# A change to a kernel

A Trainium2 kernel in Tile. Each change is traced through the code before it is run; then its result is given, and at the end why.

## The inputs

From the reference program:

~~~python
D_MODEL = 1024
BATCH = 1
SEQ = 1024
DEPTH = 2
DEC_BATCH = 1
DEC_SEQ = 32
PAST_LEN = 1024
CHUNK = 64
N_EVEN = (DEPTH + 1) // 2
N_ODD = DEPTH // 2
POOL_GROUPS = 4
POOL_WINDOWS = (2, 4, 8, 16)
POOL_WIDTH = D_MODEL // 2
POOL_GROUP_DIM = POOL_WIDTH // POOL_GROUPS
POOL_HIST = max(POOL_WINDOWS) - 1
ATT_WIDTH = D_MODEL // 2
ATT_HEADS = 8
ATT_HEAD_DIM = ATT_WIDTH // ATT_HEADS
LEFT_CHUNKS = 8
BAND = LEFT_CHUNKS * CHUNK
REL_CLIP = 128
ML_WIDTH = D_MODEL
ML_HEADS = 4
ML_HEAD_DIM = ML_WIDTH // ML_HEADS
EVEN_IN = 2 * POOL_WIDTH + 4 * ATT_WIDTH
ODD_IN = 5 * ML_WIDTH + 2 * ML_HEADS
RMS_EPS = 1e-6
LN_EPS = 1e-6
kernel_name = "chunk_pool_band_mlstm_stream"
_drawn_inputs = setup_inputs
def setup_inputs(seed: int = 0) -> dict:
    key = jax.random.key(seed)
    ks = jax.random.split(key, 20)
    nrm = jax.random.normal
    f32 = jnp.float32
    cache_rows = min(BAND, PAST_LEN)
    b_i = 0.1 * nrm(ks[16], (N_ODD, ML_HEADS), f32)
    b_f = jnp.linspace(3.0, 6.0, ML_HEADS, dtype=f32)[None, :] + 0.1 * nrm(ks[17], (N_ODD, ML_HEADS), f32)
    return {
        "x_prompt": nrm(ks[0], (BATCH, SEQ, D_MODEL), f32),
        "x_sample": nrm(ks[1], (DEC_BATCH, DEC_SEQ, D_MODEL), f32),
        "cache_pool": nrm(ks[2], (N_EVEN, DEC_BATCH, POOL_HIST, POOL_WIDTH), f32),
        "cache_k": nrm(ks[3], (N_EVEN, DEC_BATCH, cache_rows, ATT_HEADS, ATT_HEAD_DIM), f32),
        "cache_v": nrm(ks[4], (N_EVEN, DEC_BATCH, cache_rows, ATT_HEADS, ATT_HEAD_DIM), f32),
        "state_C": 0.05 * nrm(ks[5], (N_ODD, DEC_BATCH, ML_HEADS, ML_HEAD_DIM, ML_HEAD_DIM), f32),
        "state_n": 0.5 * jnp.abs(nrm(ks[6], (N_ODD, DEC_BATCH, ML_HEADS, ML_HEAD_DIM), f32)),
        "state_m": nrm(ks[7], (N_ODD, DEC_BATCH, ML_HEADS), f32),
        "norm_pre": 1.0 + 0.05 * nrm(ks[8], (DEPTH, D_MODEL), f32),
        "norm_post": 1.0 + 0.05 * nrm(ks[9], (DEPTH, D_MODEL), f32),
        "w_in_even": nrm(ks[10], (N_EVEN, D_MODEL, EVEN_IN), f32) * D_MODEL ** -0.5,
        "w_pool_mix": nrm(ks[11], (N_EVEN, POOL_GROUPS, POOL_GROUP_DIM, POOL_GROUP_DIM), f32) * POOL_GROUP_DIM ** -0.5,
        "pool_scale": 1.0 + 0.1 * nrm(ks[12], (N_EVEN, POOL_WIDTH), f32),
        "rel_bias": 0.5 * nrm(ks[13], (N_EVEN, ATT_HEADS, 2 * REL_CLIP + 1), f32),
        "w_out_even": nrm(ks[14], (N_EVEN, POOL_WIDTH + ATT_WIDTH, D_MODEL), f32) * (POOL_WIDTH + ATT_WIDTH) ** -0.5,
        "w_in_odd": nrm(ks[15], (N_ODD, D_MODEL, ODD_IN), f32) * D_MODEL ** -0.5,
        "b_gate_odd": jnp.concatenate([b_i, b_f], axis=-1),
        "mlstm_norm": 1.0 + 0.05 * nrm(ks[18], (N_ODD, ML_WIDTH), f32),
        "w_out_odd": nrm(ks[19], (N_ODD, ML_WIDTH, D_MODEL), f32) * ML_WIDTH ** -0.5,
    }
def setup_inputs(seed=0):
    import zlib
    import numpy as np
    out = dict(_drawn_inputs(seed))
    spreads = {}
    factors = {}
    for name, (base, spread) in spreads.items():
        noise = np.random.default_rng([zlib.crc32(name.encode()), seed]).standard_normal(out[name].shape)
        drawn = base * np.exp(spread * noise) if base else spread * noise
        out[name] = __import__('jax').numpy.asarray(drawn.astype(out[name].dtype))
    for name, factor in factors.items():
        out[name] = (out[name] * factor).astype(out[name].dtype)
    return out
~~~

## The kernel

This version passes the check below. Parts that the changes do not touch are left out, as marked.

~~~python
from contextlib import nullcontext
import concourse.bass as bass
import concourse.tile as tile
from concourse import bass_isa, mybir
from concourse.masks import make_identity
F32 = mybir.dt.float32
F32R = mybir.dt.float32r
AF = mybir.ActivationFunctionType
ALU = mybir.AluOpType
PSUM = bass.MemoryType.PSUM
DRAM = bass.MemoryType.DRAM
SEQ = 1024
DEC = 32
T = SEQ + DEC
GR = [(0, 384), (384, 384), (768, 288)]
NEG = -3.0e38
NPAIR = 4
NH1 = 4
NCH = 9
VW = 258
PLAN = ((("v", 1), ("q", 1), ("u", 3), ("gp", 3)), (("v", 2), ("q", 2), ("u", 2)), (("v", 3), ("q", 3), ("gp", 2)),
        (("u", 1), ("gp", 1), ("u", 0), ("gp", 0)))
def clen(c):
    return 128 if c < 8 else DEC
class Net:
# ... lines 26 to 59 left out
    def load_w(self, src, keep=None, eng=None, parts=False):
# ... lines 61 to 64 left out
        elif keep is None:
            wh = self.wp.tile([128, 8, 128], F32R, name="wh")
# ... lines 67 to 72 left out
            wr = self.wp.tile([128, 4, 128], F32, name="wr", bufs=2)
            self.wdma = nc.sync.dma_start(out=wr, in_=src[:, k]).ins
            nc.scalar.copy(out=wh[:, k], in_=wr)
            eng.tensor_tensor(out=wl[:, k], in0=wr, in1=wh[:, k].bitcast(F32), op=ALU.subtract)
        if parts:
            return (wh, wl), [lambda: part(0), lambda: part(1)]
        part(0)
        part(1)
        return wh, wl
    def mm3(self, p, w, x, ks, first, last):
        nc = self.nc
        wh, wl = w
        xh, xl = x
        for i, k in enumerate(ks):
            nc.tensor.matmul(out=p, lhsT=wh[:, k], rhs=xh[:, k], start=first and i == 0, stop=False)
            nc.tensor.matmul(out=p, lhsT=wh[:, k], rhs=xl[:, k], start=False, stop=False)
            nc.tensor.matmul(out=p, lhsT=wl[:, k], rhs=xh[:, k], start=False, stop=last and i == len(ks) - 1)
    def dense(self, w, xs, evac, groups=(0, 1, 2), pool=None):
        for gi in groups:
            s, n = GR[gi]
# ... lines 93 to 108 stand in the diff
                self.fills.pop(0)()
    def fill_all(self):
        self.fill(len(self.fills))
    def new_x(self, gi):
        n = GR[gi][1]
        xh = self.xp.tile([128, 8, n], F32R, name=f"xh{gi}")
        xl = self.xp.tile([128, 8, n], F32R, name=f"xl{gi}")
        return xh, xl
    def rnorm(self, acc, n, out, col=None, pool=None):
        self.nc.scalar.copy(out=out, in_=self.rnorm_p([acc], n, col, pool))
    def rnorm_p(self, accs, n, col=None, pool=None):
        nc = self.nc
        p = self.pn.tile([128, 512], F32, name="pm") if pool is None else pool.tile([128, 512], F32, name="pv")
        nf, rem = n // 128, n % 128
        nq = nf + (rem > 0)
        for c in range(nq):
            L = min(128, n - 128 * c)
            for i, acc in enumerate(accs):
# ... lines 127 to 129 left out
        y = self.tp.tile([128, 4], F32, name="rn_b", bufs=2) if col is None else col
# ... lines 131 to 148 left out
    def sumsq(self, acc, src, n, first, eng=None, nm="sqt"):
        nc = self.nc
        if first:
# ... lines 152 to 156 left out
    def split_x(self, x, k, src, g, eng=None, heng=None):
# ... lines 158 to 160 left out
        if g is None:
            nc.scalar.copy(out=xh[:, k], in_=src)
            eng.tensor_tensor(out=xl[:, k], in0=src, in1=xh[:, k].bitcast(F32), op=ALU.subtract)
        else:
            if heng is None:
# ... lines 166 to 170 left out
    def raw_x0(self, gi):
        s, n = GR[gi]
        xv = self.io["x"].rearrange("(k p) t -> p k t", p=128)
        if gi == 0:
            bufs = [self.lp.tile([128, 1280], F32, name="st", bufs=4) for _ in range(4)]
# ... lines 176 to 179 left out
        else:
            t = self.la.tile([128, 2, T], F32, name="qT", bufs=1)
# ... lines 182 to 205 left out
    def plain(self, dst):
        def ev(gi, s, n, p):
            self.nc.scalar.copy(out=dst[:, s:s + n], in_=p[:, :n])
        return ev
    def scaled(self, dst, sc=None):
        nc, r = self.nc, self.r0
        def ev(gi, s, n, p):
            if sc is None:
# ... lines 214 to 217 left out
        return ev
    def gated(self, dst):
        nc, r = self.nc, self.r0
        def ev(gi, s, n, p):
# ... lines 222 to 226 left out
        return ev
    def v_tokens(self, vT, pr):
        nc, io = self.nc, self.io
        vt = self.lp.tile([128, 13, 192], F32, name="vt", bufs=1)
        nc.gpsimd.memset(vt[:, :, 64:128], 2.0)
        cv = io["cv"].rearrange("(b p) c -> p b c", p=128)
        for e in range(2):
            c0 = pr * 128 + e * 64
            nc.sync.dma_start(out=vt[:, 9:13, e * 128:e * 128 + 64], in_=cv[:, :, c0:c0 + 64])
        v4 = vt.rearrange("p b (t c) -> p b t c", c=64)
        def turn(b0):
            p = self.pv.tile([128, 512], F32, name="pv") if b0 == 4 else self.pm.tile([128, 512], F32, name="pm")
            for b in range(b0, min(b0 + 4, NCH)):
                L = clen(b)
                q = p[:L, (b - b0) * 128:(b - b0) * 128 + 128]
                nc.tensor.transpose(q, vT[:, 128 * b:128 * b + L], self.ident)
                nc.scalar.mul(out=v4[:L, b, 0::2, :], in_=q.rearrange("p (t c) -> p t c", c=64), mul=self.rcol[:L, b:b + 1])
            if b0 == 8:
                for e in range(2):
                    c0 = pr * 128 + e * 64
                    cs = slice(e * 128, e * 128 + 64)
                    nc.sync.dma_start(out=io["vo"][0:512, c0:c0 + 64].rearrange("(b p) c -> p b c", p=128), in_=vt[:, 4:8, cs])
                    nc.sync.dma_start(out=io["vo"][512:544, c0:c0 + 64], in_=vt[:DEC, 8, cs])
        return vt, turn
    def stacked(self, src, nm):
        nc = self.nc
        res = []
        for e in range(2):
# ... lines 255 to 259 left out
            res.append(t)
        return res
    def swapped(self, src, nm):
        nc = self.nc
        res = []
        for e in range(2):
            t = self.lp.tile([128, SEQ], F32R, name=f"{nm}{e}", bufs=1)
            nc.scalar.copy(out=t[0:64], in_=src[e][64:128].bitcast(F32))
            nc.vector.tensor_copy(out=t[64:128], in_=src[e][0:64].bitcast(F32))
            res.append(t)
        return res
    def att_s(self, pr, e, hf, Q, KA, KB, B):
        nc = self.nc
        h = 2 * pr + e
        q0, q1 = 512 * hf, 512 * hf + 512
        far = self.far[:, h:h + 1]
# ... lines 276 to 286 stand in the diff
                for j in js:
                    a, b = max(128 * j, q0), min(128 * j + 640, q1)
                    n = b - a
                    dst = st[:, off + w:off + w + n]
                    place[j] = (dst, a, b)
                    ks = slice(128 * j, 128 * j + 128)
                    nc.tensor.matmul(out=p[:, w:w + n], lhsT=KB[e][:, ks], rhs=Q[e][:, a:b], start=True, stop=False)
                    nc.tensor.matmul(out=p[:, w:w + n], lhsT=KA[e][:, ks], rhs=Q[e][:, a:b], start=False, stop=True)
                    ra = a - 128 * j
                    m = min(max(256 - ra, 0), n)
                    if m > 0:
                        nc.vector.tensor_tensor(out=dst[:, :m], in0=p[:, w:w + m], in1=B[:, e, ra:ra + m], op=ALU.add)
                    if m < n:
                        if fars and fars[-1][1] == w + m:
                            fars[-1][1] = w + n
                        else:
                            fars.append([w + m, w + n])
                    w += n
                for a, b in fars:
                    nc.scalar.activation(out=st[:, off + a:off + b], in_=p[:, a:b], func=AF.Identity, bias=far)
                for j in js:
                    dst, a, b = place[j]
                    if b - 128 * j == 640:
                        nc.gpsimd.memset(dst[0:64, b - a - 64:b - a], NEG)
                off += w
        def soft():
            mx = self.lp.tile([128, 512], F32, name="mx", bufs=2)
            if hf == 0:
                nc.vector.tensor_copy(out=mx[:, 0:128], in_=place[0][0][:, 0:128])
                nc.vector.tensor_tensor(out=mx[:, 128:512], in0=place[0][0][:, 128:512], in1=place[1][0], op=ALU.max)
                rest = [2, 3]
            else:
                nc.vector.tensor_tensor(out=mx, in0=place[3][0], in1=place[4][0], op=ALU.max)
                rest = [2, 1, 0, 5, 6, 7]
            for j in rest:
                dst, a, b = place[j]
                nc.vector.tensor_tensor(out=mx[:, a - q0:b - q0], in0=mx[:, a - q0:b - q0], in1=dst, op=ALU.max)
            mb = self.lp.tile([128, 512], F32, name="mb", bufs=1)
            nc.gpsimd.partition_all_reduce(mb, mx, 128, bass_isa.ReduceOp.max)
            for st, js in tiles:
                for j in js:
# ... lines 328 to 338 stand in the diff
        pv = self.pv.tile([128, 512], F32, name="pv")
        order = [0, 1, 2, 3] if hf == 0 else [3, 2, 1, 0, 4, 5, 6, 7]
        for i, j in enumerate(order):
            dst, a, b = place[j]
            nc.tensor.matmul(out=pv[:, a - q0:b - q0], lhsT=vt[:, j, 64 * e:64 * e + 128], rhs=dst,
                             start=(i == 0), stop=(i == len(order) - 1))
        self.att_take(e, pv, *od, 512)
    def att_take(self, e, pv, o, d, n):
        nc = self.nc
        own, other = slice(64 * e, 64 * e + 64), slice(64 - 64 * e, 128 - 64 * e)
        nc.scalar.copy(out=o[own, :n], in_=pv[own, :n])
        nc.scalar.copy(out=d[own, :n], in_=pv[other, :n])
    def att_new(self):
        o = self.lq.tile([128, 512], F32, name="ro", bufs=1)
        d = self.lq.tile([128, 512], F32, name="rg", bufs=1)
        return o, d
    def att_out(self, pr, od, q0, q1, gate):
        nc = self.nc
        n = q1 - q0
        o, d = od
        nc.gpsimd.tensor_tensor(out=o[:, :n], in0=o[:, :n], in1=gate[:, q0:q1], op=ALU.mult)
        nc.vector.reciprocal(out=d[:, :n], in_=d[:, :n])
# ... lines 361 to 367 stand in the diff
        qd = self.lp.tile([128, 2, DEC], F32, name="qd", bufs=1)
        nc.gpsimd.memset(qd, 0.0)
        kn = self.lp.tile([128, DEC], F32, name="kn", bufs=1)
        nc.vector.tensor_copy(out=kn, in_=kT[:, SEQ:T])
        for e in range(2):
            nc.vector.tensor_copy(out=qd[64 * e:64 * e + 64, e], in_=qT[64 * e:64 * e + 64, SEQ:T])
        box = {}
        def scores():
            p = self.ps.tile([128, 512], F32, name="ps")
            p5 = p[:, 0:320].rearrange("p (b e t) -> p b e t", b=5, e=2)
            for b in range(4):
                nc.tensor.matmul(out=p5[:, b], lhsT=ck[:, 128 * b:128 * b + 128], rhs=qd, start=True, stop=True)
            nc.tensor.matmul(out=p5[:DEC, 4], lhsT=kn, rhs=qd, start=True, stop=True)
            ss = self.lp.tile([128, 5, 2, DEC], F32, name="ss", bufs=1)
            nc.gpsimd.memset(ss[:, 4], NEG)
            for e in range(2):
                h = 2 * pr + e
                nc.scalar.activation(out=ss[:, 0:3, e], in_=p5[:, 0:3, e], func=AF.Identity, bias=self.far[:, h:h + 1])
            nc.vector.tensor_tensor(out=ss[:, 3], in0=p5[:, 3], in1=B[:, :, 128:128 + DEC], op=ALU.add)
            nc.vector.tensor_tensor(out=ss[:DEC, 4], in0=p5[:DEC, 4], in1=B[:DEC, :, 0:DEC], op=ALU.add)
            m = self.lp.tile([128, 2, DEC], F32, name="sm", bufs=1)
            mb = self.lp.tile([128, 2, DEC], F32, name="smb", bufs=1)
            nc.vector.tensor_reduce(out=m, in_=ss.rearrange("p b e t -> p e t b"), axis=mybir.AxisListType.X, op=ALU.max)
            nc.gpsimd.partition_all_reduce(mb, m, 128, bass_isa.ReduceOp.max)
            for b in range(5):
                nc.vector.tensor_tensor(out=ss[:, b], in0=ss[:, b], in1=mb, op=ALU.subtract)
# ... lines 394 to 400 stand in the diff
            for e in range(2):
                c0 = 127 * e
                for b in range(5):
                    kn_ = 128 if b < 4 else DEC
                    blk = 9 + b if b < 4 else 8
                    nc.tensor.matmul(out=pv[:, e], lhsT=ss[:kn_, b, e], rhs=vt[:kn_, blk, c0:c0 + 65], start=(b == 0), stop=(b == 4))
# ... lines 407 to 418 stand in the diff
        L = 15 + SEQ + 15 + DEC
        tmp = self.la.tile([128, 2, L], F32, name="qT", bufs=1)
        src = u
        sh = 1
        i = 0
        lo = 0
        while sh < w:
            dst = tmp[:, i % 2]
            lo += sh
            nc.gpsimd.tensor_tensor(out=dst[:, lo:L], in0=src[:, lo:L], in1=src[:, lo - sh:L - sh], op=ALU.add)
            src = dst
            sh *= 2
            i += 1
        nc.vector.tensor_tensor(out=src[:, 15:15 + w - 1], in0=src[:, 15:15 + w - 1], in1=self.cnt[:, g, :w - 1], op=ALU.mult)
        for a, n in ((15, SEQ), (30 + SEQ, DEC)):
            nc.vector.scalar_tensor_tensor(out=u[:, a:a + n], in0=src[:, a:a + n], scalar=1.0 / w, in1=u[:, a:a + n],
                                           op0=ALU.mult, op1=ALU.subtract)
    def pool_mix(self, g, u, gate):
# ... lines 437 to 443 stand in the diff
                    o = 15 if a < SEQ else 30
                    nc.tensor.matmul(out=p[:, a - s:b - s], lhsT=wm, rhs=u[:, o + a:o + b], start=True, stop=True)
            mo = gate[:, s:s + n]
# ... lines 447 to 464 stand in the diff
            return self.scaled(box["kT"])
# ... lines 466 to 481 stand in the diff
        KB = self.swapped(KA, "kb")
        B = self.lp.tile([128, 2, 256], F32, name="B", bufs=1)
        for e in range(2):
# ... lines 485 to 536 stand in the diff
        U, Qc, Kc, Vc, GP, GA = 0, 4, 8, 12, 16, 20
        base = dict(u=U, gp=GP, v=Vc, q=Qc)
        seq = [Vc, Qc]
        for pr in range(NPAIR):
            seq += [Kc + pr, GA + pr] + [base[f] + g for f, g in PLAN[pr]]
        self.weng = nc.gpsimd
        wv, vparts = self.load_w(w0[seq[0]], parts=True)
        wq, qparts = self.load_w(w0[seq[1]], parts=True)
        self.wq = []
        nxt = [2]
        def take(want):
            assert seq[nxt[0]] == want
            if not self.wq:
                self.wq.append(self.load_w(w0[want]))
            nxt[0] += 1
            if nxt[0] < len(seq):
                self.wq.append(self.load_w(w0[seq[nxt[0]]], None, self.weng))
            return self.wq.pop(0)
        self.r0 = self.tp.tile([128, T], F32, name="r", bufs=1)
        self.rcol = self.cp.tile([128, NCH], F32, name="rcol")
        xs = {}
        raws = {}
        def load(gi):
            raws[gi], loads, cuts = self.raw_x0(gi)
            xs[gi] = self.new_x(gi)
            extra = {0: vparts[0], 1: qparts[0], 3: vparts[1], 4: qparts[1]} if gi == 0 else {}
            for i, f in enumerate(loads):
                f()
                for k in range(*cuts[i]):
                    self.split_x(xs[gi], k, raws[gi][k], self.g_pre[0], None, nc.vector if gi == 0 and k % 2 else None)
                if i in extra:
                    extra[i]()
        def norm(gi):
            s, n = GR[gi]
# ... lines 571 to 573 left out
            self.rnorm(acc[:, :n], n, self.r0[:, s:s + n], self.rcol[:, 3 * gi:3 * gi + 3],
                       self.pv if gi == 1 else None)
        vrow, qrow = self.row(), self.row()
        evv, evq = self.plain(vrow), self.scaled(qrow, 0.125)
        def qdense(gi):
            p = self.ps.tile([128, 512], F32, name="ps")
            self.mm3(p[:, :GR[gi][1]], wq, xs[gi], range(8), True, True)
            return p
        load(0)
        s, n = GR[0]
        pv = self.pd.tile([128, 512], F32, name="pd")
        pq = self.ps.tile([128, 512], F32, name="ps")
        for k in range(8):
            self.mm3(pv[:, :n], wv, xs[0], [k], k == 0, k == 7)
            self.mm3(pq[:, :n], wq, xs[0], [k], k == 0, k == 7)
        evv(0, s, n, pv)
        load(1)
        self.consts2()
        self.dense(wv, xs, evv, (1,))
# ... lines 593 to 597 left out
        evq(1, *GR[1], pq)
        self.dense(wv, xs, evv, (2,))
        pq = qdense(2)
        norm(2)
        evq(2, *GR[2], pq)
        self.bias_table()
        self.mix = self.dr.tile([1024, T], F32, name="mix")
        self.cnt = self.cp.tile([128, 4, 15], F32, name="cnt")
        for g in range(4):
            w = 2 << g
            for t in range(w - 1):
                nc.gpsimd.memset(self.cnt[:, g, t:t + 1], float(w) / (t + 1))
        self.fills = []
        rows = {("v", 0): vrow, ("q", 0): qrow}
        pools = {}
        def do_v(pr):
# ... lines 614 to 625 stand in the diff
                u = self.lq.tile([128, 15 + SEQ + 15 + DEC], F32, name="u", bufs=1)
                pools["u", g] = u
                nc.gpsimd.memset(u[:, 0:15], 0.0)
                nc.sync.dma_start(out=u[:, 15 + SEQ:30 + SEQ], in_=io["cpT"][c0:c0 + 128])
                def ev(gi, s, n, p):
                    for a, b in ((s, min(s + n, SEQ)), (max(s, SEQ), s + n)):
                        if a < b:
                            o = 15 if a < SEQ else 30
                            nc.vector.tensor_tensor(out=u[:, o + a:o + b], in0=p[:, a - s:b - s], in1=self.r0[:, a:b], op=ALU.mult)
                return ev
            def after():
                u = pools["u", g]
# ... lines 638 to 659 stand in the diff
        self.late = {0: pools["gp", 0]}
        yield
    def out_proj(self, wsrc, gpost, late, resid, finish, ytiles=(), nx0=4, nopen=2, end=False, w2=2, anchor=None):
        nc = self.nc
        tc = self.tc
        mv = self.mix.rearrange("(k p) t -> p k t", p=128)
        early = [k for k in range(8) if k not in late]
        steps = []
        ws = []
        ytiles = list(ytiles)
        for gi in range(3):
            s, n = GR[gi]
            x = self.new_x(gi)
            for k in early + list(late):
                if k in late:
                    src = late[k][:, s:s + n]
                else:
                    xr = self.tp.tile([128, 384], F32, name="xr", bufs=2)
# ... lines 678 to 680 left out
                with tc.issue_after(anchor) if gi and anchor is not None else nullcontext():
# ... lines 682 to 685 left out
            def evac(m, p):
                if gi == 0 and ytiles:
                    y = ytiles.pop(0)
                else:
                    y = self.lp.tile([128, 384], F32, name="y", bufs=11)
                ys.append(y)
                if end and gi == 2 and m == 7:
                    sq = self.tp.tile([128, 384], F32, name="sqt", bufs=2)
                    nc.scalar.activation(out=sq[:, :n], in_=p, func=AF.Square)
                    accs.append(sq[:, :n])
# ... lines 696 to 698 left out
            batches = [list(range(nopen))] + [[m] for m in range(nopen, 8)] if gi == 0 else [[m] for m in range(8)]
            for ms in batches:
                opened = []
                for m in ms:
                    while gi == 0 and len(ws) <= min(ms[-1] + 1, 7):
                        i = len(ws)
                        ws.append(self.load_w(wsrc[i], None if i < 2 else w2 if i == 2 else i))
# ... lines 706 to 708 left out
                    p = (self.pn.tile([128, 512], F32, name="pm") if gi == 0 and m == 3 and end else self.pd.tile([128, 512], F32, name="pd"))[:, :n]
                    self.mm3(p, w, x, early, True, False)
                    opened.append((m, w, p))
                for m, w, p in opened:
                    self.mm3(p, w, x, list(late), False, True)
                    evac(m, p)
                for _ in range(2):
                    if steps:
                        steps.pop(0)()
            while steps:
                steps.pop(0)()
            if end and gi == 2:
# ... lines 721 to 732 left out
            steps = [lambda k=k, one=one: one(k) for k in range(8)]
        return steps
    def out_last(self, ys, accs, resid, s, n, finish):
        nc = self.nc
        x0 = []
        for k in range(8):
            t = self.lp.tile([128, 384], F32, name="x0", bufs=8)
            nc.sync.dma_start(out=t[:, :n], in_=resid[128 * k:128 * k + 128, s:s + n])
            x0.append(t[:, :n])
# ... lines 742 to 748 left out
        nc, wp = self.nc, self.wp
        wr = wp.tile([128, 8, 64], F32, name="wr", bufs=2)
        nc.sync.dma_start(out=wr, in_=self.io["w1g"])
        wh = wp.tile([128, 8, 128], F32R, name="wh")
# ... lines 753 to 755 left out
    def gate_rows(self, xs, wh, gr, gis):
        nc, io, lp = self.nc, self.io, self.lp
        for gi in gis:
            s, n = GR[gi]
            xh, xl = xs[gi]
            p = self.pd.tile([128, 512], F32, name="pd")
# ... lines 762 to 770 left out
        nc, io, lp = self.nc, self.io, self.lp
# ... lines 772 to 780 left out
        def small(nm, bufs=1):
# ... lines 782 to 852 left out
    def tokens(self, src, dst, lo, off):
        nc = self.nc
        for c0, nc_, L in ((0, 4, 128), (4, 4, 128), (8, 1, DEC)):
# ... lines 856 to 859 left out
            d = dst[:L, c0:c0 + nc_, off:off + 128]
            nc.scalar.copy(out=d, in_=q)
            if lo is not None:
                nc.vector.tensor_tensor(out=lo[:L, c0:c0 + nc_, off:off + 128], in0=q, in1=d.bitcast(F32), op=ALU.subtract)
    def head_qkv(self, h, take, xs, first=None):
        nc, lp = self.nc, self.lp
        qT = first or self.la.tile([128, 2, T], F32, name="qT", bufs=1)
        for d in range(2):
            if first is None:
                self.dense(take(), xs, self.scaled(qT[:, d]))
        kT = lp.tile([128, 2, T], F32, name="kT", bufs=1)
# ... lines 871 to 876 left out
        for d in range(2):
            self.dense(take(), xs, self.scaled(kT[:, d], 1.0 / 16))
            self.tokens(kT[:, d], K, None, 128 * d)
        for d in range(2):
            vT = self.la.tile([128, T], F32, name="row", bufs=2)
            self.dense(take(), xs, self.scaled(vT))
            self.tokens(vT, Vh, Vl, 128 * d)
        return qT, kT, K, (Vh, Vl)
    def split(self, nm, shape, bufs):
        return [self.lp.tile(shape, F32R, name=nm + x, bufs=bufs) for x in ("h", "l")]
    def mmv(self, p, a, v, first, last):
        nc = self.nc
        (ah, al), (vh, vl) = a, v
        nc.tensor.matmul(out=p, lhsT=ah, rhs=vh, start=first, stop=False)
        nc.tensor.matmul(out=p, lhsT=ah, rhs=vl, start=False, stop=False)
        nc.tensor.matmul(out=p, lhsT=al, rhs=vh, start=False, stop=last)
    def head_mix(self, h, qT, kT, K, V):
        nc, io, lp = self.nc, self.io, self.lp
        num = lp.tile([128, NCH, 257], F32, name="num", bufs=1)
        nc.gpsimd.memset(num[:, 8], 0.0)
        st = lp.tile([128, NCH, 6], F32, name="bst", bufs=1)
# ... lines 898 to 904 left out
        for c in range(NCH):
# ... lines 906 to 915 left out
            D = lp.tile([128, 128], F32, name="D", bufs=3)
            nc.scalar.activation(out=D[:L, :L], in_=Mb[:L], func=AF.Exp, scale=-1.0, bias=self.ct[:L, c, h:h + 1])
            self.causal(D[:L, :L], L)
            ps = self.ps.tile([128, 512], F32, name="ps")
            for d in range(2):
                nc.tensor.matmul(out=ps[:L, :L], lhsT=kT[:, d, t], rhs=qT[:, d, t], start=(d == 0), stop=(d == 1))
            S = lp.tile([128, 128], F32, name="S", bufs=2)
            Sp = [x[:L, :L] for x in self.split("S", [128, 128], 2)]
            nc.vector.tensor_tensor(out=S[:L, :L], in0=ps[:L, :L], in1=D[:L, :L], op=ALU.mult)
            nc.scalar.copy(out=Sp[0], in_=S[:L, :L])
            nc.vector.tensor_tensor(out=Sp[1], in0=S[:L, :L], in1=Sp[0].bitcast(F32), op=ALU.subtract)
            pn = self.pv.tile([128, 512], F32, name="pv")[:L, 0:VW]
            self.mmv(pn, Sp, v, True, C is None)
            if C is not None:
                qa = lp.tile([128, 2, 128], F32, name="qa", bufs=2)
                qp = [x[:, :, :L] for x in self.split("qa", [128, 2, 128], 2)]
                for d in range(2):
                    nc.gpsimd.tensor_tensor(out=qa[:, d, :L], in0=qT[:, d, t], in1=Ab, op=ALU.mult)
# ... lines 934 to 938 left out
            nc.vector.bn_stats(out=st[:, c], in_=num[:, c, 0:256])
            nc.vector.bn_aggr(out=mv[:, c], in_=st[:, c])
            wK = [x[:L] for x in self.split("wK", [128, 256], 2)]
            nc.scalar.mul(out=wK[0], in_=K[:L, c], mul=D[:L, L - 1:L])
            nc.vector.scalar_tensor_tensor(out=wK[1], in0=K[:L, c], scalar=D[:L, L - 1:L], in1=wK[0].bitcast(F32),
                                           op0=ALU.mult, op1=ALU.subtract)
            Cn = lp.tile([128, 2, VW], F32, name="C", bufs=2)
            for d in range(2):
# ... lines 947 to 949 left out
                if C is None:
# ... lines 951 to 961 left out
    def head_out(self, h, num, mv, box):
        nc, lp = self.nc, self.lp
# ... lines 964 to 977 left out
        for c0 in range(0, NCH, 2):
            cs = range(c0, min(c0 + 2, NCH))
            p = self.pv.tile([128, 512], F32, name="pv")
            pr = p.rearrange("p (d t) -> p d t", d=2)
            w = 0
            for c in cs:
# ... lines 984 to 986 left out
                for d in range(2):
                    nc.tensor.transpose(pr[:, d, w:w + L], hn[:L, 128 * d:128 * d + 128], self.ident[:L, :L])
                w += L
            for d in range(2):
                z = box["z", d][:, 128 * c0:128 * c0 + w]
                nc.vector.scalar_tensor_tensor(out=z, in0=pr[:, d, :w], scalar=self.qgain[:, 2 * h + d:2 * h + d + 1],
                                               in1=z, op0=ALU.mult, op1=ALU.mult)
            end = 128 * c0 + w
            if h < 3:
                for a, n in GR:
                    if done <= a and a + n <= end:
                        done = a + n
                        for d in range(2):
                            m0 = 256 * h + 128 * d
                            nc.sync.dma_start(out=self.mix[m0:m0 + 128, a:a + n], in_=box["z", d][:, a:a + n])
    def head_gate(self, h, take, xs, box):
        nc, lp, r = self.nc, self.lp, self.r0
        for d in range(2):
            def make_o(d=d):
                to = lp.tile([128, T], F32, name="go", bufs=1)
                box["o", d] = to
# ... lines 1008 to 1012 left out
            def make_z(d=d):
# ... lines 1014 to 1016 left out
                box["z", d] = z
                ev = self.gated(z)
                to = box["o", d]
                def ev_z(gi, s, n, p):
                    ev(gi, s, n, p)
# ... lines 1022 to 1024 left out
            self.later(take, xs, make_o)
            self.later(take, xs, make_z)
    def layer1(self):
# ... lines 1028 to 1033 left out
        def take():
            nxt[0] += 1
            return self.load_w(w1[seq[nxt[0] - 1]])
        self.fills = []
        self.late = {}
        xs, first = yield take
        for h in range(NH1):
            ops = self.head_qkv(h, take, xs, first if h == 0 else None)
            box = {}
            self.head_gate(h, take, xs, box)
            mixed = self.head_mix(h, *ops)
            self.fill_all()
            self.head_out(h, *mixed, box)
        yield
    def run(self):
        tc, nc, io = self.tc, self.nc, self.io
        with tc.tile_pool(name="cp", bufs=1) as self.cp, tc.tile_pool(name="xp", bufs=1) as self.xp, \
                tc.tile_pool(name="wp", bufs=2) as self.wp, tc.tile_pool(name="tp", bufs=2) as self.tp, \
                tc.tile_pool(name="dr", bufs=1, space=DRAM) as self.dr, \
                tc.tile_pool(name="pd", bufs=3, space=PSUM) as self.pd, \
# ... lines 1054 to 1059 left out
            def fin0(gi, k, y):
                s, n = GR[gi]
# ... lines 1062 to 1069 left out
            def fin1(gi, k, y):
                s, n = GR[gi]
                nc.sync.dma_start(out=io["y"][128 * k:128 * k + 128, s:s + n], in_=y)
            with tc.tile_pool(name="la", bufs=1, reuse_waits="tile") as self.la:
                with tc.tile_pool(name="lq", bufs=1, reuse_waits="tile") as self.lq:
                    l0 = self.layer0()
                    with tc.tile_pool(name="lp0", bufs=1, reuse_waits="tile") as self.lp, tc.tile_pool(name="ps", bufs=3, reuse_waits="tile", space=PSUM) as self.ps, \
                            tc.tile_pool(name="pv", bufs=1, reuse_waits="tile", space=PSUM) as self.pv:
                        next(l0)
                    with tc.tile_pool(name="lp0b", bufs=1, reuse_waits="tile") as self.lp, tc.tile_pool(name="pn", bufs=2, reuse_waits="tile", space=PSUM) as self.pn:
                        next(l0)
                        r1 = self.tp.tile([128, T], F32, name="r", bufs=1)
                        yb = self.la.tile([128, 5, 384], F32, name="qT", bufs=1)
                        yc = self.lq.tile([128, 2, 384], F32, name="u", bufs=1)
                        yt = [yb[:, i] for i in range(5)] + [yc[:, i] for i in range(2)]
                        steps = self.out_proj(io["w0o"], self.g_post[0], self.late, io["x"], fin0, yt)
                        self.r0 = r1
                        l1 = self.layer1()
                        take = next(l1)
                        q0 = self.la.tile([128, 2, T], F32, name="qT", bufs=1)
                        ws = [take(), take()]
                        steps.pop(0)()
                        for d in range(2):
                            self.dense(ws[d], x1, self.scaled(q0[:, d]), (0, 1))
                        for f in steps:
# ... lines 1095 to 1097 left out
                with tc.tile_pool(name="lp1", bufs=1, reuse_waits="tile") as self.lp, tc.tile_pool(name="ps", bufs=2, reuse_waits="tile", space=PSUM) as self.ps, \
                        tc.tile_pool(name="pv", bufs=2, reuse_waits="tile", space=PSUM) as self.pv:
# ... lines 1100 to 1104 left out
                with tc.tile_pool(name="lp1b", bufs=1, reuse_waits="tile") as self.lp, tc.tile_pool(name="pn1", bufs=2, reuse_waits="tile", space=PSUM) as self.pn:
                    q = self.la.tile([128, 2, T], F32, name="qT", bufs=1)
# ... lines 1107 to 1152 left out
def kernel(**inputs):
# ... lines 1154 to 1159 left out
    for name, a in arrays.items():
        io[name] = nc.dram_tensor(f"in_{name}", a.shape, mybir.dt.from_np(a.dtype), kind="ExternalInput").ap()
    for name, shape in OUTS.items():
        io[name] = nc.dram_tensor(f"out_{name}", shape, F32, kind="ExternalOutput").ap()
# ... lines 1164 to 1168 left out
~~~

## The check

Each version is built for the chip and then run in the instruction-level simulator with its race detector on. The run must end, and the outputs must be finite and agree with the reference within bounds. A version can fail by a data race, a semaphore race, a deadlock, NaN or inf, wrong values, a read of memory that it has not written, or a refusal by the build. The simulator fills memory that was never written with NaN and refuses most reads of bytes that still belong to an earlier tile. Tile gives a tile its slot at its first write; tiles of one tag take their slots in the order in which the code first writes them, while other ready work may be reordered; a deadlock over slots is found when the kernel is built.

## Change 1, to the kernel above

~~~diff
--- before.py
+++ after.py
@@ -93,16 +93,32 @@
             p = self.pd.tile([128, 512], F32, name="pd") if pool is None else pool.tile([128, 512], F32, name="ps")
             self.mm3(p[:, :n], w, xs[gi], range(8), True, True)
             evac(gi, s, n, p)
-    def later(self, take, xs, make, after=None):
+    def later(self, take, xs, make, after=None, fine=False):
         box = {}
+        def begin():
+            box["w"] = take()
+            box["ev"] = make()
         def step(gi):
             if gi == 0:
-                box["w"] = take()
-                box["ev"] = make()
+                begin()
             self.dense(box["w"], xs, box["ev"], (gi,))
             if gi == 2 and after is not None:
                 after()
-        self.fills += [lambda gi=gi: step(gi) for gi in range(3)]
+        def piece(gi, k):
+            s, n = GR[gi]
+            if k == 0:
+                if gi == 0:
+                    begin()
+                box["p"] = self.pd.tile([128, 512], F32, name="pd")
+            self.mm3(box["p"][:, :n], box["w"], xs[gi], [k], k == 0, k == 7)
+            if k == 7:
+                box["ev"](gi, s, n, box["p"])
+                if gi == 2 and after is not None:
+                    after()
+        if fine:
+            self.fills += [lambda gi=gi, k=k: piece(gi, k) for gi in range(3) for k in range(8)]
+        else:
+            self.fills += [lambda gi=gi: step(gi) for gi in range(3)]
     def fill(self, n=1):
         for _ in range(n):
             if self.fills:
@@ -276,11 +292,14 @@
         place = {}
         tiles = []
         banks = (((0,), (1, 3), (2,)),) if hf == 0 else (((0, 2), (3,), (1,)), ((4,), (5, 7), (6,)))
-        def scores(group):
-            st = self.lp.tile([128, 1280], F32, name="st", bufs=4)
-            tiles.append((st, [j for js in group for j in js]))
-            off = 0
-            for js in group:
+        off = 0
+        def scores(group, i):
+            nonlocal off
+            if i == 0:
+                tiles.append((self.lp.tile([128, 1280], F32, name="st", bufs=4), [j for js in group for j in js]))
+                off = 0
+            st = tiles[-1][0]
+            for js in group[i:i + 1]:
                 p = self.ps.tile([128, 512], F32, name="ps")
                 w = 0
                 fars = []
@@ -328,11 +347,11 @@
                     dst, a, b = place[j]
                     nc.vector.tensor_tensor(out=dst, in0=dst, in1=mb[:, a - q0:b - q0], op=ALU.subtract)
                 nc.scalar.activation(out=st, in_=st, func=AF.Exp)
-        def step(i):
-            scores(banks[i])
-            if i == len(banks) - 1:
+        def step(b, i):
+            scores(banks[b], i)
+            if b == len(banks) - 1 and i == 2:
                 soft()
-        return place, [lambda i=i: step(i) for i in range(len(banks))]
+        return place, [lambda b=b, i=i: step(b, i) for b in range(len(banks)) for i in range(3)]
     def att_pv(self, e, hf, place, vt, od):
         nc = self.nc
         q0 = 512 * hf
@@ -361,7 +380,7 @@
         nc.vector.tensor_tensor(out=o[:, :n], in0=o[:, :n], in1=d[:, :n], op=ALU.mult)
         r0 = 512 + 128 * pr
         nc.sync.dma_start(out=self.mix[r0:r0 + 128, q0:q1], in_=o[:, :n])
-    def att_sample(self, pr, qT, kT, vt, B, gate):
+    def att_sample(self, pr, qT, kT, own, B):
         nc, io = self.nc, self.io
         ck = self.lp.tile([128, 512], F32, name="ck", bufs=1)
         nc.sync.dma_start(out=ck, in_=io["ckT"][128 * pr:128 * pr + 128, :])
@@ -394,7 +413,7 @@
             nc.scalar.activation(out=ss, in_=ss, func=AF.Exp)
             box["ss"] = ss
         def values():
-            ss = box["ss"]
+            ss, vt = box["ss"], own["vt"]
             o = self.lp.tile([DEC, 2, 64], F32, name="so", bufs=1)
             rec = self.lp.tile([DEC, 2], F32, name="srec", bufs=1)
             pv = self.pv.tile([128, 512], F32, name="pv")[:DEC, 0:130].rearrange("p (e c) -> p e c", e=2)
@@ -407,12 +426,15 @@
                 v0, d0 = (0, 64) if e == 0 else (1, 0)
                 nc.vector.reciprocal(out=rec[:, e:e + 1], in_=pv[:, e, d0:d0 + 1])
                 nc.vector.tensor_scalar(out=o[:, e], in0=pv[:, e, v0:v0 + 64], scalar1=rec[:, e:e + 1], scalar2=None, op0=ALU.mult)
+            box["o"] = o
+        def turn():
+            o, gate = box["o"], own["gate"]
             p = self.ps.tile([128, 512], F32, name="ps")
             nc.tensor.transpose(p[:, :DEC], o.rearrange("p e c -> p (e c)"), self.ident[:DEC, :DEC])
             mo = self.lp.tile([128, DEC], F32, name="smo", bufs=1)
             nc.vector.tensor_tensor(out=mo, in0=p[:, :DEC], in1=gate[:, SEQ:T], op=ALU.mult)
             nc.sync.dma_start(out=self.mix[512 + 128 * pr:640 + 128 * pr, SEQ:T], in_=mo)
-        return scores, values
+        return scores, (values, turn)
     def pool_sums(self, g, u):
         nc, io = self.nc, self.io
         w = 2 << g
@@ -437,7 +459,7 @@
         nc, io = self.nc, self.io
         wm = self.lq.tile([128, 128], F32, name="wm", bufs=1)
         nc.sync.dma_start(out=wm, in_=io["wmix"][g])
-        for s, n in GR:
+        def piece(s, n):
             p = self.pm.tile([128, 512], F32, name="pm")
             for a, b in ((s, min(s + n, SEQ)), (max(s, SEQ), s + n)):
                 if a < b:
@@ -447,18 +469,23 @@
             nc.vector.scalar_tensor_tensor(out=mo, in0=p[:, :n], scalar=self.hscale[:, g:g + 1], in1=mo, op0=ALU.mult, op1=ALU.mult)
             if g != 0:
                 nc.sync.dma_start(out=self.mix[128 * g:128 * g + 128, s:s + n], in_=mo)
-    def dense_steps(self, n):
-        for _ in range(n):
-            if not self.fills:
-                return
+        return [lambda s=s, n=n: piece(s, n) for s, n in GR]
+    def along(self, events, n=999):
+        events = sorted(events, key=lambda e: e[0])
+        i = 0
+        while i < n and self.fills:
+            while events and events[0][0] <= i:
+                events.pop(0)[1]()
             self.fill()
+            i += 1
             for d in self.due:
                 d[0] -= 1
             while self.due and self.due[0][0] < 0:
                 self.due.pop(0)[1]()
+        for e in events:
+            e[1]()
     def pair(self, pr, take, xs, rows, do, before, Kc, GA):
-        nc, D = self.nc, self.dense_steps
-        kT = None
+        nc = self.nc
         box = {}
         def make_k():
             box["kT"] = self.row()
@@ -466,16 +493,10 @@
         def make_ga():
             box["gate"] = self.lp.tile([128, T], F32, name="ga", bufs=1)
             return self.gated(box["gate"])
-        D(99)
         qT = rows["q", pr]
         Q = self.stacked(qT, "qa")
-        self.later(lambda: take(Kc + pr), xs, make_k)
-        self.later(lambda: take(GA + pr), xs, make_ga)
-        before = list(before)
-        D(1)
-        if before:
-            before.pop(0)()
-        D(2)
+        self.later(lambda: take(Kc + pr), xs, make_k, fine=True)
+        self.along([(8, f) for f in before[:1]])
         kT = box["kT"]
         nc.sync.dma_start(out=self.io["ko"][128 * pr:128 * pr + 128], in_=kT[:, 512:T])
         KA = self.stacked(kT, "ka")
@@ -485,52 +506,37 @@
             src = self.ext[2 * pr + e, 0:1, 128:129]
             nc.sync.dma_start(out=B[:, e], in_=bass.AP(tensor=src.tensor, offset=src.offset, ap=[[383, 128], [1, 256]]))
         nc.gpsimd.memset(B[64:128, :, 0:64], NEG)
-        D(2)
-        if before:
-            before.pop(0)()
-        vt, turn = self.v_tokens(rows["v", pr], pr)
-        D(1)
-        gate = box["gate"]
-        s_scores, s_values = self.att_sample(pr, qT, kT, vt, B, gate)
+        self.later(lambda: take(GA + pr), xs, make_ga, fine=True)
+        ev = [(14, f) for f in before[1:]]
+        def values():
+            box["vt"], turn = self.v_tokens(rows["v", pr], pr)
+            box["turn"] = turn
+            turn(0)
+        s_scores, s_values = self.att_sample(pr, qT, kT, box, B)
+        ev += [(10, s_scores), (17, values), (20, lambda: box["turn"](4))]
+        self.along(ev)
+        gate, vt = box["gate"], box["vt"]
         for f, g in PLAN[pr]:
             do[f](g)
-        n = len(self.fills)
-        def S(e, hf):
-            return self.att_s(pr, e, hf, Q, KA, KB, B)
-        p00, s00 = S(0, 0)
-        p01, s01 = S(1, 0)
-        p10, s10 = S(0, 1)
-        p11, s11 = S(1, 1)
-        s_scores()
-        s00[0]()
-        turn(0)
-        turn(4)
-        D(1)
-        s01[0]()
-        turn(8)
-        D(1)
-        s10[0]()
-        D(1)
-        s10[1]()
-        D(1 if n == 9 else 2)
-        od0 = self.att_new()
-        self.att_pv(0, 0, p00, vt, od0)
-        D(1)
-        self.att_pv(1, 0, p01, vt, od0)
-        self.att_out(pr, od0, 0, 512, gate)
-        s11[0]()
-        D(1)
-        s11[1]()
-        D(1)
-        s_values()
-        box["od"] = None
-        def first():
-            box["od"] = self.att_new()
-            self.att_pv(0, 1, p10, vt, box["od"])
-        def second():
-            self.att_pv(1, 1, p11, vt, box["od"])
-            self.att_out(pr, box["od"], 512, 1024, gate)
-        return [first, second]
+        end = pr == NPAIR - 1
+        place, ev = {}, []
+        for e, hf, at in ((0, 0, 1), (1, 0, 8), (0, 1, 16), (1, 1, 46 if end else 54)):
+            place[e, hf], steps = self.att_s(pr, e, hf, Q, KA, KB, B)
+            ev += [(at + 2 * i, f) for i, f in enumerate(steps)]
+        ev.append((4, lambda: box["turn"](8)))
+        od = {}
+        def pv(e, hf):
+            if e == 0:
+                od[hf] = self.att_new()
+            self.att_pv(e, hf, place[e, hf], vt, od[hf])
+            if e == 1:
+                self.att_out(pr, od[hf], 512 * hf, 512 * hf + 512, gate)
+        ev += [(36 if end else 42, lambda: pv(0, 0)), (44 if end else 50, lambda: pv(1, 0))]
+        ev += [(62 + 5 * i, f) for i, f in enumerate(s_values)]
+        if end:
+            ev += [(72, lambda: pv(0, 1)), (95, lambda: pv(1, 1))]
+        self.along(ev)
+        return [lambda: pv(0, 1), lambda: pv(1, 1)]
     def layer0(self):
         nc, io, tc = self.nc, self.io, self.tc
         w0 = io["w0"]
@@ -614,12 +620,12 @@
             def make():
                 rows["v", pr] = self.row()
                 return self.plain(rows["v", pr])
-            self.later(lambda: take(Vc + pr), xs, make)
+            self.later(lambda: take(Vc + pr), xs, make, fine=True)
         def do_q(pr):
             def make():
                 rows["q", pr] = self.row()
                 return self.scaled(rows["q", pr], 0.125)
-            self.later(lambda: take(Qc + pr), xs, make)
+            self.later(lambda: take(Qc + pr), xs, make, fine=True)
         def do_u(g):
             c0 = 128 * g
             def make():
@@ -638,22 +644,20 @@
                 nc.sync.dma_start(out=io["uo"][c0:c0 + 128, 0], in_=u[:, SEQ:15 + SEQ])
                 nc.sync.dma_start(out=io["uo"][c0:c0 + 128, 1], in_=u[:, 30 + SEQ + 17:30 + SEQ + 32])
                 self.pool_sums(g, u)
-            self.later(lambda: take(U + g), xs, make, after)
+            self.later(lambda: take(U + g), xs, make, after, True)
         def do_gp(g):
             def make():
                 pools["gp", g] = self.lq.tile([128, T], F32, name="gp", bufs=1)
                 return self.gated(pools["gp", g])
             self.later(lambda: take(GP + g), xs, make,
-                       lambda: self.due.append([0 if g == 0 else 2, lambda: self.pool_mix(g, pools["u", g], pools["gp", g])]))
+                       lambda: self.due.extend([0 if g == 0 else 20 + 4 * i, f] for i, f in
+                                               enumerate(self.pool_mix(g, pools["u", g], pools["gp", g]))), True)
         self.due = []
         last = []
+        do = dict(u=do_u, gp=do_gp, v=do_v, q=do_q)
         with tc.manual_schedule(engines={mybir.EngineType.PE}):
             for pr in range(NPAIR):
-                last = self.pair(pr, take, xs, rows, dict(u=do_u, gp=do_gp, v=do_v, q=do_q), last, Kc, GA)
-            self.dense_steps(2)
-            last[0]()
-            self.dense_steps(99)
-            last[1]()
+                last = self.pair(pr, take, xs, rows, do, last, Kc, GA)
             while self.due:
                 self.due.pop(0)[1]()
         yield
~~~

### Trace

1. The hunks in diff order.
- `later` gains `fine`: 24 pieces per projection, with one `pd` tile held across the eight pieces of a group.
- `att_s`: `scores(group, i)` handles one bank per call. It touches `ps`, `st` and a shared `off`; there are 3 or 6 steps.
- `att_sample`: takes `own`, and its tail is split into `values` and `turn`.
- `pool_mix`: one piece per group of `GR`, touching `pm`, `wm`, `u` and `gp`.
- `along` replaces `dense_steps` and fires events by fill index; `self.due` counts down per fill.
- `pair`: K, GA and PLAN phases with timed events, touching `ga`, `vt`, `ro`, `rg` and the rows.
- `layer0`: everything is fine-grained. The due delays become `20 + 4 * i`, or 0 for g 0. The PE stays under `manual_schedule`.

2. `piece`. At gi=0,k=0 `begin()` fills `box["w"]` and `box["ev"]`, then `box["p"]` is allocated. k=0 gives `mm3` first=True, k=3 gives False/False, and k=7 gives last=True and then evacuates. `mm3` uses `start=first and i == 0`, so one start opens the bank and one stop closes it. Other matmuls that fall between pieces write `ps`, `pv` or `pm`, which are other banks. The accumulation is sound.

3. Does `off` survive the split? For hf=1, bank 0: i=0 appends a tile and sets off=0; i=1 and i=2 use `tiles[-1][0]` and the grown `off`. Bank 1, i=0 makes a second tile. Each `att_s` call has its own closure, and `soft()` runs only at the last bank with i==2. The columns are the same as before.

4. `st`, bufs=4. Pair 0 writes A at event 1, B at 8, C at 16 and D at 22. E comes at 54, after pv(0,0) at 42 has read A; F comes at 60, after pv(1,0) at 50. In the last pair E is at 46 after 36, and F at 52 after 44. C and D are read by the next pair's `before[:1]` at K fill 8, and E and F by `before[1:]` at GA fill 14, both ahead of the next main phase. This tag is free of a cycle.

5. `vt`, bufs=1: `v_tokens` runs at GA event 17, behind the previous pair's last `att_pv` at 14. `turn(4)` at 20 takes `pv`, whose earlier user was issued at 14. `turn(8)` at main event 4 precedes pv(0,0) at 42. The sample values at 62 read `own["vt"]`, which was set long before. `box["o"]` is set at 62 and read at 67. With 72 fills both events still fire, and `for e in events` would flush any left over.

6. `ga`, bufs=1: the new gate's first write is the evacuation at GA fill 7, while the old gate is read by `att_out` at event 14. That evacuation has to wait. The PE meanwhile needs pd tile 1 (fills 0-7) and tile 2 (fills 8-13), then reaches the old pair's `att_pv` before fill 14. Two of three pd tiles are enough, so this wait resolves. It raises the same question for other single-slot tiles whose evacuations can be held back.

7. Rows: `row()` is left out, so its slot count is unseen. K's first row write is at fill 7. The query row's readers, `stacked` and the `qd` copies, use no PE result of that phase. No blockage follows from the printed lines.

8. `due` arithmetic. `do_gp`'s `after` runs inside the fill of gi=2,k=7 and extends `due` with 20, 24 and 28. `along` decrements in that same iteration to 19, 23 and 27. After m further fills they are 19-m, 23-m and 27-m, and an entry fires when negative: m = 20, 24 and 28.

9. Pair 0: gp 3 ends at main fill 95, so its pieces fire after K fills 19 and 23 and GA fill 3. The next `u` tile, u2, starts at main fill 48 of pair 1. That leaves ample room. gp 2 ends pair 2, and its pieces fire in pair 3's K and GA phases, before u1 starts. Clear as well.

10. Pair 3: PLAN is u1, gp1, u0, gp0. Fills 0-23 are u1, 24-47 gp1, 48-71 u0 and 72-95 gp0. gp1's `after` runs in fill 47, so pool_mix(1) pieces are issued after fills 67, 71 and 75. Each has `nc.tensor.matmul(out=p[:, a - s:b - s], lhsT=wm, rhs=u[:, o + a:o + b], ...)`. The third, GR[2], still reads u1 after fill 75.

11. Can u0 get its slot before that? `u = self.lq.tile([128, 15 + SEQ + 15 + DEC], F32, name="u", bufs=1)` gives one slot. u0's memset is traced at fill 48 and needs u1 released, which requires all u1 accessors, including the matmul after fill 75. So u0's evacuation `nc.vector.tensor_tensor(out=u[:, o + a:o + b], in0=p[...], ...)` cannot run for any group until then.

12. pd tiles held: u0 gi=0 from fill 48, gi=1 from 56, gi=2 from 64. All three wait on the blocked u0 evacuations. `tc.tile_pool(name="pd", bufs=3, space=PSUM)` has exactly three. Fill 72, gp0 gi=0 k=0, needs a fourth, and its first write is a PE matmul. The GR[2] piece is behind fills 72-75 in PE code order.

13. Could reordering escape? `with tc.manual_schedule(engines={mybir.EngineType.PE})` covers the loop, so PE instructions keep their written order; only other engines may move. The pieces at 67 and 71 do run, since `pm`, `wm` and u1 are ready, but they do not release u1. The cycle is: fill 72 matmul → pd slot → u0 evacuation → u slot → GR[2] mix matmul → behind fill 72 on the PE.

14. Comparison with the earlier count: delay 2 fired after three decrements, that is after u0's gi=1 step. Only two pd tiles were then held and the third step came later. The new 28 further fills pass the 24 fills of a whole projection, so the margin is lost by four fills. This agrees with the earlier version passing.

15. Remaining places. pool_mix(0) has delay 0: its entries start at 0, drop to -1 in the same iteration and fire together after fill 95, in order, with u0 and gp0 live. `wm` bufs=1 is loaded when `after` runs, and the previous mix has been issued by then. `ro` and `rg` for od[1] at event 72 follow att_out(0) at 44. No new operand puts PSUM on GpSimd. These raise no fault.

16. Weighing: the finding in step 12 does not depend on timing. It is a slot cycle fixed by PE order, one u slot and three pd slots, and it arises in the last pair. No race or wrong value is seen ahead of it, and a slot deadlock is found at build. The forecast is that the build reports a deadlock.

Verdict before the run: it deadlocks (chance of passing: 4 in 100).

### Result

The version deadlocked.

~~~text
DeadlockException: Deadlock detected!
Tile u_3680 (needed by I-3681, InstMemset from kernel.py::634) is waiting for a slot of tag 'u' (without tag= or offset=, a tile's tag is its name) of pool 'lq' (bufs=1); all of that tag's slots are held by u_3320.
Tile wm_3963 (needed by I-3964, InstDMACopy from kernel.py::461) is waiting for a slot of tag 'wm' (without tag= or offset=, a tile's tag is its name) of pool 'lq' (bufs=1); all of that tag's slots are held by wm_3662.
Tile xr_3998 (needed by I-3999, InstDMACopy from kernel.py::683) is waiting for a slot of tag 'xr' (without tag= or offset=, a tile's tag is its name) of pool 'tp' (bufs=2); all of that tag's slots are held by xr_3990, xr_3994.
Tile wr_4043 (needed by I-4044, InstDMACopy from kernel.py::74) is waiting for a slot of tag 'wr' (without tag= or offset=, a tile's tag is its name) of pool 'wp' (bufs=2); all of that tag's slots are held by wr_4033, wr_4037.
Tile wh_4031 (needed by I-4035, InstTensorCopy from kernel.py::75) is waiting for a slot of tag 'wh' (without tag= or offset=, a tile's tag is its name) of pool 'wp' (bufs=2); all of that tag's slots are held by wh_3670, wh_4021.
Tile pd_3856 (needed by I-3857, InstMatmult from kernel.py::87) is waiting for a slot of tag 'pd' (without tag= or offset=, a tile's tag is its name) of pool 'pd' (bufs=3); all of that tag's slots are held by pd_3683, pd_3752, pd_3795.
Tile xh0_3988 (needed by I-3992, InstTensorCopy from kernel.py::178) is waiting for a slot of tag 'xh0' (without tag= or offset=, a tile's tag is its name) of pool 'xp' (bufs=1); all of that tag's slots are held by xh0_109.
If the tiles on a line above must be live at the same time, raise bufs= for their tag or give some of them another tag.
  line 1168, in kernel: with tile.TileContext(nc, schedule_with_timeline_sim=True) as tc:
~~~

## Trying a fix

Steps 10 to 13 found this. In the message, u_3680 waits for u_3320, and pd_3856 for pd_3683, pd_3752 and pd_3795, three u0 groups. The last pool_mix(1) piece must precede fill 72; only the delay `20 + 4 * i` prevents that.

~~~diff
--- before.py
+++ after.py
@@ -651,5 +651,5 @@
                 return self.gated(pools["gp", g])
             self.later(lambda: take(GP + g), xs, make,
-                       lambda: self.due.extend([0 if g == 0 else 20 + 4 * i, f] for i, f in
+                       lambda: self.due.extend([0 if g == 0 else 12 + 4 * i, f] for i, f in
                                                enumerate(self.pool_mix(g, pools["u", g], pools["gp", g]))), True)
         self.due = []
~~~

Delays 12, 16 and 20 put the pool_mix(1) pieces after fills 59, 63 and 67. The last PE read of u1 then precedes fill 72, so u0 can take its slot and release the first pd tile. gp3 and gp2 pieces move wholly into the following K phase, after fills 11, 15 and 19. No tile grows. The remaining risk is a second slot cycle or race hidden by this one, perhaps through the unseen row or pm counts. Chance of passing: 86 in 100.

The patched version passed the check.

The run confirms that issuing the gp1 pieces earlier breaks the slot cycle, and no second fault showed; the patched version was not run on a chip. The patch cures the fault. It gives up eight fills of delay per piece, for gp2 and gp3 as well, which the cycle did not require; by the trace's count the last gp1 delay could be as high as 24. The forecast's doubt about `row` and `pm` rests on left-out lines.

## Why change 1 failed

The deciding rule comes from the code: with one `u` slot, three `pd` slots and the PE order kept by `manual_schedule`, the last reader of the old `u` tile must be issued before the PE asks for a fourth `pd` tile. Before the change, the short delay, counted in coarse steps, issued the whole mix while u0 held two `pd` tiles.

On a chip. The build stops while the instructions are being ordered, so no program exists and nothing reaches a chip.

The trace in hindsight. The forecast before the first run was right, and by the real cause. Steps 10 to 13 decided it and hold, as does the four-fill overrun in step 14.

Step 7 rests on the left-out `row()`. Step 13 takes the `pm` slots as free, and that pool's size is not printed. The message lists no `st`, `vt` or `ga` wait, but the build stopped before the end, so it does not settle them alone. The patched version keeps those lines and passed, which supports steps 4 to 6. No second fault was named.

To carry over. When work is cut into finer steps and a delayed reader is counted in those steps, recount where its last piece lands in the fixed PE order. It must be issued before the PE asks for another PSUM slot while every slot holds a result that cannot be evacuated until the next writer of the single-slot tile gets its slot.
